# A change to a kernel

A Trainium2 kernel in raw Bass. Each change is traced through the code before it is run; then its result is given, and at the end why.

## The inputs

From the reference program:

~~~python
D_MODEL = 1024
BATCH = 1
SEQ = 512
DEPTH = 2
CHUNK = 64
Q_BLOCK = 128
N_A_LAYERS = DEPTH // 2
N_B_LAYERS = DEPTH - N_A_LAYERS
CONV_WIDTH = 31
D_FF = 4 * D_MODEL
N_HEADS = 8
QK_NOPE_DIM = 128
QK_ROPE_DIM = 64
QK_HEAD_DIM = QK_NOPE_DIM + QK_ROPE_DIM
V_HEAD_DIM = 128
Q_LORA_RANK = 384
KV_LORA_RANK = 256
ROPE_BASE = 10000.0
RMS_EPS = 1e-6
LN_EPS = 1e-5
DEPTH_2 = 1
DN_HEADS = 4
DN_HEAD_DIM = 128
DN_WIDTH = DN_HEADS * DN_HEAD_DIM
DN_QKV_WIDTH = 3 * DN_WIDTH
DN_CONV = 4
DN_CHUNK = 64
SWA_HEADS = 8
SWA_KV_HEADS = 2
SWA_HEAD_DIM = 64
SWA_GROUP = SWA_HEADS // SWA_KV_HEADS
SWA_WIDTH = SWA_HEADS * SWA_HEAD_DIM
SWA_KV_WIDTH = SWA_KV_HEADS * SWA_HEAD_DIM
WINDOW = 128
SWA_BLOCK = 128
REL_BUCKETS = 32
REL_MAX_DIST = 128
N_BRANCHES = 2
D_FF_2 = ((8 * D_MODEL // 3 + 255) // 256) * 256
D_IN = DN_QKV_WIDTH + DN_WIDTH + 2 * DN_HEADS + SWA_WIDTH + 2 * SWA_KV_WIDTH + N_BRANCHES * D_MODEL
EPS = 1e-6
_drawn_inputs = setup_inputs
def setup_inputs(seed=0):
    out = dict(first_inputs(seed))
    for name, value in second_inputs(seed + 1).items():
        if name != "x":
            out[name + "_2"] = value
    return out
def setup_inputs(seed=0):
    import zlib
    import numpy as np
    out = dict(_drawn_inputs(seed))
    spreads = {}
    factors = {'conv_b_pw1': 2.763,
     'conv_ln_b': 2.687,
     'mla_q_norm_g': 3.72,
     'attn_norm_2': 8.0,
     'dn_out_norm_2': 8.0,
     'swa_q_norm_2': 8.0,
     'swa_k_norm_2': 8.0,
     'swa_sinks_2': 200.0,
     'rel_bias_2': 23.291,
     'ffn_norm_2': 7.877}
    for name, (base, spread) in spreads.items():
        noise = np.random.default_rng([zlib.crc32(name.encode()), seed]).standard_normal(out[name].shape)
        drawn = base * np.exp(spread * noise) if base else spread * noise
        out[name] = __import__('jax').numpy.asarray(drawn.astype(out[name].dtype))
    for name, factor in factors.items():
        out[name] = (out[name] * factor).astype(out[name].dtype)
    return out
~~~

## The kernel

This version passes the check below. Parts that the changes do not touch are left out, as marked.

~~~python
import math
from contextlib import ExitStack
import concourse.bass as bass
from concourse import mybir
from concourse.alu_op_type import AluOpType as ALU
F32 = mybir.dt.float32
F32R = mybir.dt.float32r
ACT = mybir.ActivationFunctionType
AX_X = mybir.AxisListType.X
P = 128
SEQ = 512
TT = SEQ // P
D = 1024
DT = D // P
# ... lines 15 to 18 left out
PE_TAPS, POOL_TAPS = 4, 7
# ... lines 20 to 23 left out
DN_H, DN_TAPS, DN_CH = 4, 4, 64
SW_H, SW_D = 8, 64
D_FF2 = 2816
FF2_TILES = (8, 8, 6)
CW = 2048
# ... lines 29 to 32 left out
RELW = 3 * P
CONST_COLS = {}
_at = 0
for _name, _n in (("ident", P), ("ones", P), ("half_ones", P), ("inv_mask", 6 * P),
                  ("decay_mask", P), ("decay_mask_t", P), ("tri", P), ("rev", P)):
# ... lines 38 to 40 left out
COLS = {}
_at = 2
for _name, _n in (("max", 8), ("neg_max", 8), ("row_sum", 8), ("inv_sum", 8), ("sink_exp", 8),
                  ("ba", 8 * TT), ("beta", DN_H * TT), ("dt_in", DN_H * TT), ("decay", DN_H * TT),
                  ("abs_in", DN_H * TT), ("soft", DN_H * TT), ("cum", DN_H * TT), ("cum_exp", DN_H * TT),
                  ("beta_exp", DN_H * TT), ("rev_exp", DN_H * TT), ("a_log", DN_H), ("dt_bias", DN_H),
                  ("sinks", SW_H), ("a_exp", DN_H), ("state_decay", 4 * DN_H), ("rel", SW_H)):
# ... lines 48 to 52 left out
for _name, _n in (("mix_pre", 16), ("mix_post", 16), ("ffn_pre", 16), ("ffn_post", 16), ("b_pw1", 16),
                  ("b_dw", 8), ("ln_g", 8), ("ln_b", 8), ("b_pw2", 8), ("q_norm", 3), ("kv_in", 8),
                  ("kv_norm", 2), ("attn_norm", 8), ("dn_out", 1), ("ffn_norm", 8), ("swa_q", 1),
                  ("swa_k", 1), ("w_dw", 8 * TAPS), ("dn_conv", 12 * DN_TAPS)):
    VEC[_name] = _at
    _at += _n
N_VEC = _at
START, WIDTH = {}, []
for _name, _w in (("pw1", [CW] * 8), ("pw2", [CW] * 4), ("ffn_0", [CW] * 32), ("latent", [CW] * 3),
                  ("uk", [512] * 4), ("uq", [768] * 6), ("uv", [512] * 4), ("wo", [CW] * 4),
                  ("ffn_1", [CW] * 32), ("sk", [CW]), ("sq", [CW] * 2), ("sv_ba", [DT * (P + 8)]),
                  ("qkv", [CW] * 6), ("z", [CW] * 2), ("side", [1536] * 8), ("gate0", [CW] * 4),
                  ("dn", [1024] * 4),
                  ("w_out", [CW] * 4), ("ffn_2", [CW] * 30 + [1536] * 4)):
    START[_name] = len(WIDTH)
    WIDTH += _w
# ... lines 69 to 77 stand in the diff
_last = {}
for _i, (_name, _n, _r) in enumerate(STAGES):
    STAGE_NO[_name], SQUARES0[_name], READS0[_name], SQUARES[_name] = _i, _a, _b, _n
    _a += _n
    _b += _r
    _banks = (6, 7) if _name in ("swa_k0", "swa_k1", "swa_q2", "swa_q3", "dn_out1", "dn_out3") else (4, 5)
    STAT_BANKS[_name] = _banks
    ROOTS_BEFORE[_name], READS_BEFORE[_name] = _last.get(_banks, (0, 0))
# ... lines 86 to 93 stand in the diff
    found, c = [], first
    while c < last:
        n = 1
        while c + n < last and WIDTH[c + n] == WIDTH[c] and c + n not in breaks:
            n += 1
        found.append((c, n))
        c += n
    return found
def build(nc, A, out):
    ctx = ExitStack()
    with ctx:
        def sb(name, shape, dt=F32):
            return ctx.enter_context(nc.sbuf_tensor(name, shape, dt))
        def sem(name):
            return ctx.enter_context(nc.semaphore(name))
        wraw = sb("wraw", [P, 2, CW])
        whi = sb("whi", [P, 2, CW], F32R)
        wlo = sb("wlo", [P, 2, CW], F32R)
        resid = sb("resid", [P, DT, SEQ])
        xh = sb("xh", [P, DT, SEQ], F32R)
        xl = sb("xl", [P, DT, SEQ], F32R)
        hh = sb("hh", [P, DT, SEQ], F32R)
        hl = sb("hl", [P, DT, SEQ], F32R)
        Y = sb("Y", [P, DT, SEQ])
        Z = sb("Z", [P, 16, SEQ])
        E = sb("E", [P, 6, SEQ])
        SQ = sb("SQ", [P, 2, SEQ])
        NT = sb("NT", [P, 2, SEQ])
        RS = sb("RS", [P, SEQ])
# ... lines 123 to 125 left out
        ps = ctx.enter_context(nc.psum_tensor("ps", [P, 8, SEQ], F32))
# ... lines 127 to 136 left out
        ident, ones, half_ones = map(const, ("ident", "ones", "half_ones"))
        def vec(name, i=0):
            return PV[:, VEC[name] + i:VEC[name] + i + 1]
        eps_rms, eps_ln = small[:, 0:1], small[:, 1:2]
# ... lines 141 to 152 left out
        rel_scratch = nc.dram_tensor("rel_scratch", (SW_H, P, RELW), F32, kind="Internal")
        sv_tok = E[:, 4, :]
        SLOTS, UNIT0, STAT = 16, 32, 0
        UNIT_SCORE, UNIT_TURN, UNIT_OUT = (5, 4), 6, 7
# ... lines 157 to 174 left out
        HALF = SEQ // 2
        TOK = (slice(0, HALF), slice(HALF, SEQ))
        sq_half = SQ[:, :, :].rearrange("p a (h n) -> p (a h) n", n=HALF)
        presum, PRE_SUMS = NT[:, 0, :], 6
        POST = (ps[:, 4, 0:HALF], ps[:, 5, 0:HALF])
        ROWS, KK, KQ, K_TOK, V_TOK, A_TURN, W_BANK, U_BANK = 5, 2, 3, 0, 1, 5, 0, 1
        LEVEL_P, LEVEL_QR = (0, 1), (2, 3)
        WS, OUT, STATE = 4, 4, 5
        SIDE_GATE, SIDE_TERM = 6, 7
        branch_scratch = nc.dram_tensor("branch_scratch", (DT, P, SEQ), F32, kind="Internal")
        branch_pair = [E[:, 0:2, :], E[:, 2:4, :], E[:, 4:6, :], Y[:, 6:8, :]]
# ... lines 186 to 190 left out
        hi_ready, lo_ready, chunk_done = sem("hi_ready"), sem("lo_ready"), sem("chunk_done")
        pair_free = [sem("pair_free_even"), sem("pair_free_odd")]
# ... lines 193 to 196 left out
        post_sq, post_added, evac_half, half_done, post_summed, post_root, scaled, resid_half = map(
            sem, ("post_sq", "post_added", "evac_half", "half_done", "post_summed", "post_root", "scaled",
                  "resid_half"))
        pre_hi, pre_lo, q_hi, q_lo, pre_sq, pre_added, pre_summed, pre_root = map(
# ... lines 201 to 203 left out
        split_hi, split_done = sem("split_hi"), sem("split_done")
        gate_ready, taps_done, conv_ready = sem("gate_ready"), sem("taps_done"), sem("conv_ready")
        diag_ready, pe_taps_done, products_scaled, products_added = map(
            sem, ("diag_ready", "pe_taps_done", "products_scaled", "products_added"))
        mean_summed, centred = sem("mean_summed"), sem("centred")
        hidden_sq, hidden_hi, hidden_ready = map(sem, ("hidden_sq", "hidden_hi", "hidden_ready"))
        out_stored = sem("out_stored")
        tables_loaded, rows_loaded = sem("tables_loaded"), sem("rows_loaded")
        rel_summed, rel_copied, rel_stored, bias_loaded, rel_ones = map(
            sem, ("rel_summed", "rel_copied", "rel_stored", "bias_loaded", "rel_ones"))
        rotated, roped = sem("rotated"), sem("roped")
        scores_ready, max_ready, probs_ready, probs_scaled, probs_turned, probs_back, pv_done = map(
            sem, ("scores_ready", "max_ready", "probs_ready", "probs_scaled", "probs_turned", "probs_back",
                  "pv_done"))
        slot_done, slot_free, z_free, dn_sq, dn_summed, dn_root, dn_normed = map(
            sem, ("slot_done", "slot_free", "z_free", "dn_sq", "dn_summed", "dn_root", "dn_normed"))
        ba_ready, softplus_in, softplus_out, decay_ready, decay_summed, decay_exps, beta_exp_ready = map(
            sem, ("ba_ready", "softplus_in", "softplus_out", "decay_ready", "decay_summed", "decay_exps",
                  "beta_exp_ready"))
        dn_taps_done, dn_silu_ready = sem("dn_taps_done"), sem("dn_silu_ready")
        spread_ready, rows_summed, products_ready, tokens_turned = map(
            sem, ("spread_ready", "rows_summed", "products_ready", "tokens_turned"))
        row_exp_ready, diffs_ready, decays_ready, a_ready, qk_ready, qe_ready, tok_ready = map(
            sem, ("row_exp_ready", "diffs_ready", "decays_ready", "a_ready", "qk_ready", "qe_ready", "tok_ready"))
        a_turned, at_ready, level_p, level_m, level_qr, level_t, wu_ready, wu_copied = map(
            sem, ("a_turned", "at_ready", "level_p", "level_m", "level_qr", "level_t", "wu_ready", "wu_copied"))
        ws_ready, new_ready, o_ready, o_copied, state_ready = map(
            sem, ("ws_ready", "new_ready", "o_ready", "o_copied", "state_ready"))
# ... lines 232 to 237 stand in the diff
                return vec("w_dw", k * DT + 2 * h + j)
            return PV[:, bass.ds(h * 2 + (VEC["w_dw"] + k * DT + j), 1)]
        def shifted(k, j, h=0):
            t = 2 * h + j if isinstance(h, int) else h * 2 + j
            return U[:, t, k:k + SEQ] if isinstance(h, int) else U[:, bass.ds(t, 1), k:k + SEQ]
        def gated(eng, j, h=0):
            eng.wait_ge(pair_free[j % 2], h + (j // 2 + 1))
        def pair(c):
            return 2 * (c % 2)
        _p = pair(START["sv_ba"])
        sv_ba = ps[:, _p:_p + 2, 0:2 * (P + 8)].rearrange("p b (t n) -> p b t n", t=2)
        def emptied(eng, c, h=0):
            eng.wait_ge(pair_free[c % 2], h + (c // 2 + 1))
        def multiplied(eng, c, h=0):
            eng.wait_ge(chunk_done, h * 2 + (c + 1))
        def post_gain(i):
# ... lines 254 to 260 stand in the diff
            return sets
        def rs_pair(tok=slice(0, SEQ)):
# ... lines 263 to 268 stand in the diff
                p, w = c % 2, WIDTH[c]
                if c >= 2:
                    sp.wait_ge(lo_ready, h * 2 + (c - 1))
                src = A["stream"][c, :, 0:w] if isinstance(h, int) else A["stream"][bass.ds(h * 2 + c, 1), :, 0:w]
                dst = wraw[:, p, 0:w]
                if not isinstance(h, int):
                    src = src.rearrange("a p n -> p (a n)")
                sp.dma_start(dst, src).then_inc(raw_loaded[p], 16)
            sp.dma_start(K[:, 0:2 * P], A["consts"][:, 0:2 * P]).then_inc(ones_loaded, 16)
            for j in range(0, DT, 2):
                sp.dma_start(resid[:, j:j + 2, :], A["x"][:, j:j + 2, :]).then_inc(x_loaded[j // 2], 16)
            sp.dma_start(PV[:, :], A["vecs"]).then_inc(vecs_loaded, 16)
# ... lines 281 to 286 left out
            sp.dma_start(Z[:, 13:16, :], A["tables"]).then_inc(tables_loaded, 16)
            for c, n in runs(2, N_CHUNK, (START["pw2"] + 2, START["ffn_0"] + 4, START["ffn_1"] + 4)
                              + tuple(range(START["side"] + 4, START["side"] + 13))):
                if START["side"] + 4 <= c < START["side"] + 12:
                    j = c - START["side"] - 4
                    emptied(sp, START["side"] + j)
                    sp.dma_start(branch_scratch.ap()[j], RS[:, :]).then_inc(branch_stored, 16)
# ... lines 294 to 306 left out
                if c == START["ffn_1"] + 4:
                    sp.wait_ge(rel_stored, 16)
                    sp.wait_ge(resid_half, DT * (MIX1 + 1))
                    for h in range(SW_H):
                        src = bass.AP(rel_scratch, h * P * RELW + P - 1, [[RELW - 1, P], [1, 2 * P]])
# ... lines 312 to 326 left out
        def _(pool):
# ... lines 328 to 358 left out
        def _(act):
            steps = [0]
            def step(ins):
                steps[0] += 1
                ins.then_inc(act_step, 1)
                act.wait_ge(act_step, steps[0])
            def head(c, h=0):
                if isinstance(h, int) and c + 2 * h >= N_CHUNK:
                    return
                p = c % 2
                w = WIDTH[c + 2 * h] if isinstance(h, int) else CW
                act.wait_ge(raw_loaded[p], h * 16 + 16 * (c // 2 + 1))
                if c >= 2:
                    act.wait_ge(chunk_done, h * 2 + (c - 1))
                act.activation(whi[:, p, 0:w], wraw[:, p, 0:w], ACT.Copy).then_inc(hi_ready, 1)
            def square(stage, src, j=0):
                at = SQUARES0[stage] + j
                if at >= 2:
                    act.wait_ge(squares_summed, at - 1)
                act.activation(SQ[:, at % 2, :], src, ACT.Square).then_inc(squares_ready, 1)
            def root(stage, n_feat, eps):
                sums, rt = STAT_BANKS[stage]
                act.wait_ge(squares_summed, SQUARES0[stage] + SQUARES[stage])
                if READS_BEFORE[stage]:
                    act.wait_ge(root_read, READS_BEFORE[stage])
                step(act.activation(ps[:, rt, :], ps[:, sums, :], ACT.Ln, scale=1.0 / n_feat, bias=eps))
                act.activation(ps[:, rt, :], ps[:, rt, :], ACT.Exp, scale=-0.5).then_inc(root_ready, 1)
            def stats(stage, src, ready, n_feat, eps):
                for j in range(SQUARES[stage]):
# ... lines 388 to 401 stand in the diff
                    act.activation(dst(j), NT[:, (SPLIT0[name] + j) % 2, :], ACT.Copy).then_inc(split_hi, 1)
            def root_table():
                act.preload_act_table_set("natural_log_exp_and_others")
            def boundary(i):
                last = LAST[i]
                def post_square(m, half):
                    if half:
                        emptied(act, last - 3 + m)
                    else:
                        act.wait_ge(evac_half, 2 * i + m - 1)
                    s = 2 * (m - 2)
                    act.activation(sq_half[:, s:s + 2, :], Y[:, 2 * m:2 * m + 2, TOK[half]],
                                   ACT.Square).then_inc(post_sq, 1)
                def post_root_of(half):
                    act.wait_ge(post_summed, 2 * i + half + 1)
                    step(act.activation(POST[half], POST[half], ACT.Ln, scale=1.0 / D, bias=eps_rms))
                    act.activation(POST[half], POST[half], ACT.Exp, scale=-0.5).then_inc(post_root, 1)
                def high(s, j, half):
                    (name, at, hi, _), hi_sem, _, _ = pre_norms(i)[s]
                    act.wait_ge(resid_half, DT * i + DT // 2 * half + j // 2 + 1)
                    act.activation(hi[:, j, TOK[half]], resid[:, j, TOK[half]], ACT.Copy,
                                   scale=vec(name, at + j)).then_inc(hi_sem, 1)
                def pre_squares(half):
                    for m in range(DT // 2):
                        act.wait_ge(resid_half, DT * i + DT // 2 * half + m + 1)
# ... lines 427 to 462 left out
            def pre_root_of(i):
                act.wait_ge(pre_summed, i + 1)
                sums = ps[:, PRE_SUMS, :]
                step(act.activation(sums, sums, ACT.Ln, scale=1.0 / D, bias=eps_rms))
                act.activation(RS[:, :], sums, ACT.Exp, scale=-0.5).then_inc(pre_root, 1)
                if i == FFN1:
                    act.activation(ps[:, ROOT, :], sums, ACT.Exp, scale=-0.5).then_inc(root_ready, 1)
# ... lines 470 to 482 left out
            c0 = START["pw1"]
            with act.Fori(0, 4) as h:
                for j in range(2):
# ... lines 486 to 494 left out
                    for i in range(POOL_TAPS):
# ... lines 496 to 498 left out
                        act.activation(product[i].unsqueeze(1), shifted(PE_TAPS + i, j, h), ACT.Copy,
                                       scale=tap(PE_TAPS + i, j, h)).then_inc(products_scaled, 1)
# ... lines 501 to 504 left out
            base = SPLIT0["ln"]
            for j in range(DT):
# ... lines 507 to 509 left out
                step(act.activation(NT[:, (base + j) % 2, :], Y[:, j, :], ACT.Silu,
                                    scale=vec("ln_g", j), bias=vec("ln_b", j)))
                act.activation(hh[:, j, :], NT[:, (base + j) % 2, :], ACT.Copy).then_inc(split_hi, 1)
            root_table()
            c0 = START["pw2"]
            boundary(MIX0)
            def ffn(layer):
                c0 = START[f"ffn_{layer}"]
# ... lines 518 to 634 left out
            def unit_exps(u):
# ... lines 636 to 639 left out
                for h in range(2):
                    at = ps[:, UNIT_SCORE[u % 2], h * 2 * P:h * 2 * P + unit_keys(u)]
# ... lines 642 to 718 left out
            for t in range(TT):
# ... lines 720 to 744 left out
                act.activation(vb_u[par], ps[:, U_BANK, :], ACT.Copy).then_inc(wu_copied, 1)
# ... lines 746 to 749 left out
            def merge_gates(m):
                c = START["gate0"] + m
                multiplied(act, c)
                act.activation(Z[:, 4 + 2 * m:6 + 2 * m, :], ps[:, pair(c):pair(c) + 2, :],
                               ACT.Sigmoid).then_inc(pair_free[c % 2], 1)
                head(c + 2)
            act.wait_ge(o_copied, 2 * TT)
            base = SPLIT0["dn"]
            for m in range(2):
                for i in (2 * m, 2 * m + 1):
                    square(f"dn_out{i}", Z[:, i, :])
                merge_gates(m)
                root_table()
                for i in (2 * m, 2 * m + 1):
                    root(f"dn_out{i}", P, eps_rms)
                for i in (2 * m, 2 * m + 1):
                    act.wait_ge(gated_ready, i + 1)
                    act.activation(hh[:, 4 + i, :], NT[:, (base + i) % 2, :], ACT.Copy).then_inc(split_hi, 1)
# ... lines 768 to 799 stand in the diff
            def step(ins):
                steps[0] += 1
                ins.then_inc(dve_step, 1)
                dve.wait_ge(dve_step, steps[0])
            def take_root(stage):
                dve.wait_ge(root_ready, STAGE_NO[stage] + 1)
            def norm_split(name, src, gain, hi, lo, n=8, between=None):
                take_root(name)
                base = SPLIT0[name]
                def rest(j):
                    dve.wait_ge(split_hi, base + j + 1)
                    dve.tensor_tensor(lo(j), NT[:, (base + j) % 2, :], hi(j), ALU.subtract).then_inc(split_done, 1)
                for j in range(n):
                    if between:
                        between(j)
                    if base + j >= 2:
                        dve.wait_ge(split_done, base + j - 1)
                    dve.scalar_tensor_tensor(out=NT[:, (base + j) % 2, :], in0=src(j), scalar=gain(j),
                                             in1=ps[:, ROOT, :], op0=ALU.mult, op1=ALU.mult).then_inc(root_read, 1)
                    if j:
                        rest(j - 1)
                rest(n - 1)
            def boundary(i, full, evacuate):
                last = LAST[i]
# ... lines 824 to 830 left out
                def scale(j, half):
                    dve.scalar_tensor_tensor(out=Y[:, j, TOK[half]], in0=Y[:, j, TOK[half]], scalar=post_gain(i)(j),
                                             in1=POST[half], op0=ALU.mult, op1=ALU.mult).then_inc(scaled, 1)
                def add(m, half):
# ... lines 835 to 837 left out
                def low(s, j, half):
                    (name, at, hi, lo), hi_sem, lo_sem, base = pre_norms(i)[s]
                    dve.wait_ge(hi_sem, base + DT * half + j + 1)
                    dve.scalar_tensor_tensor(out=lo[:, j, TOK[half]], in0=resid[:, j, TOK[half]], scalar=vec(name, at + j),
                                             in1=hi[:, j, TOK[half]], op0=ALU.mult,
                                             op1=ALU.subtract).then_inc(lo_sem, 1)
                def weights_low(c):
                    p, w = c % 2, WIDTH[c]
                    dve.wait_ge(hi_ready, c + 1)
                    dve.wait_ge(lo_ready, c)
                    multiplied(dve, c - 2)
                    dve.tensor_tensor(wlo[:, p, 0:w], wraw[:, p, 0:w], whi[:, p, 0:w],
                                      ALU.subtract).then_inc(lo_ready, 1)
# ... lines 851 to 928 left out
            def gate(j, h=0):
                dve.wait_ge(gate_ready, h * 2 + (j + 1))
                at = j % 2
# ... lines 932 to 984 left out
                    dve.tensor_tensor(hl[:, j - 2, :], NT[:, (SPLIT0["ln"] + j - 2) % 2, :], hh[:, j - 2, :],
                                      ALU.subtract).then_inc(split_done, 1)
# ... lines 987 to 1235 left out
            def spread_decay(t):
                k0 = COLS["decay"][0] + DN_H * t
# ... lines 1238 to 1269 left out
            for t in range(TT):
                par = t % 2
                tok = slice(t * P, (t + 1) * P)
# ... lines 1273 to 1284 left out
                c0 = COLS["state_decay"][0] + 8 * par
# ... lines 1286 to 1302 left out
                for lv in range(6):
                    mask = const("inv_mask")[:, lv * P:(lv + 1) * P].unsqueeze(1).to_broadcast([P, 2, P])
                    for g in range(2):
                        hs = slice(g * HALF, (g + 1) * HALF)
                        if lv:
                            dve.wait_ge(level_p, 10 * t + 2 * lv + g - 1)
                            src = ps[:, LEVEL_P[g], 0:HALF]
                        else:
                            src = a_mat[:, hs]
# ... lines 1312 to 1340 left out
            base = SPLIT0["dn"]
            def gated_rest(i):
                dve.wait_ge(split_hi, base + i + 1)
                dve.tensor_tensor(hl[:, 4 + i, :], NT[:, (base + i) % 2, :], hh[:, 4 + i, :],
                                  ALU.subtract).then_inc(split_done, 1)
            for i in range(DN_H):
                take_root(f"dn_out{i}")
                dve.scalar_tensor_tensor(out=Z[:, i, :], in0=Z[:, i, :], scalar=vec("dn_out"),
                                         in1=ps[:, STAT_BANKS[f"dn_out{i}"][1], :],
                                         op0=ALU.mult, op1=ALU.mult).then_inc(root_read, 1)
                dve.wait_ge(root_read, READS0[f"dn_out{i}"] + 1)
                dve.wait_ge(split_done, base + i - 1)
                dve.tensor_tensor(NT[:, (base + i) % 2, :], Z[:, i, :], Z[:, 12 + i, :],
                                  ALU.mult).then_inc(gated_ready, 1)
# ... lines 1355 to 1404 stand in the diff
                n, base = SQUARES[stage], SQUARES0[stage]
                tiles = tiles or range(n)
                if ROOTS_BEFORE[stage] and tiles[0] == 0:
                    pe.wait_ge(root_ready, ROOTS_BEFORE[stage])
                for j in tiles:
# ... lines 1410 to 1422 stand in the diff
                    pe.wait_ge(pair_free[c % 2], h + c // 2)
            def passes(hi, lo, whi_, wlo_):
                return ((whi_, hi), (whi_, lo), (wlo_, hi))
            def project(c, hi, lo, h=0, k_tiles=DT, k0=0, need=None, second=None, second_need=None,
                        paired=True, midway=None, hooks={}):
                start_chunk(c, h)
                p = c % 2
                order = ([(n, k) for k in range(k_tiles) for n in range(2)] if need and paired else
                         [(n, k) for n in range(2) for k in range(k_tiles)])
                for n, k in order:
                    if midway and (n, k) == (1, 0):
                        midway()
                    if (n, k) in hooks:
                        hooks[(n, k)]()
                    if n and second:
                        hi, lo = second
                    if need and n == 0:
                        need(k)
                    if second_need and n == 1:
                        second_need(k)
                    w = slice(k * 2 * P + n * P, k * 2 * P + (n + 1) * P)
                    for q, (wt, xt) in enumerate(passes(hi, lo, whi, wlo)):
                        ins = pe.matmul(ps[:, 2 * p + n, :], wt[:, p, w], xt[:, k0 + k, :],
                                        start=k == 0 and q == 0, stop=k == k_tiles - 1 and q == 2)
                ins.then_inc(chunk_done, 1)
            def project_half(c, half, hi, lo, need=None, second=None, second_need=None, midway=None):
                if half == 0:
                    start_chunk(c)
                p = c % 2
                order = ([(n, k) for k in range(DT) for n in range(2)] if need and not second else
                         [(n, k) for n in range(2) for k in range(DT)])
                for n, k in order:
                    if midway and (n, k) == midway[0]:
                        midway[1]()
                    if n and second:
                        hi, lo = second
                    if need and n == 0:
                        need(k)
                    if second_need and n == 1:
                        second_need(k)
                    w = slice(k * 2 * P + n * P, k * 2 * P + (n + 1) * P)
                    for q, (wt, xt) in enumerate(passes(hi, lo, whi, wlo)):
                        ins = pe.matmul(half_bank(c, half)[:, n, :], wt[:, p, w], xt[:, k, TOK[half]],
                                        start=(n, k, q) == (0, 0, 0), stop=(n, k, q) == (1, DT - 1, 2))
                if half:
                    ins.then_inc(chunk_done, 1)
                elif c in LAST or c + 1 in LAST:
                    ins.then_inc(half_done, 1)
# ... lines 1471 to 1480 left out
            def boundary(i, hi, lo):
                last = LAST[i]
                sets = pre_norms(i)
                def need(s, half):
                    _, _, lo_sem, base = sets[s]
# ... lines 1486 to 1490 left out
                hi, lo = sets[0][0][2:]
                two = i == FFN0
                def pre_sums():
                    pe.wait_ge(pre_added, 2 * i + 2)
                    pe.matmul(ps[:, PRE_SUMS, :], ones, Z[:, 0, :], start=True, stop=True).then_inc(pre_summed, 1)
                for half in range(2):
                    project_half(last + 1, half, hi, lo, need=need(0, half),
                                 midway=((0, 4), lambda: post_sums(i, 1, (3, 4))) if half == 0 else None)
                    project_half(last + 2, half, hi, lo, second=sets[1][0][2:] if two else None,
                                 second_need=need(1, half) if two else None,
                                 midway=((1, 4 if two else 0), pre_sums) if half else None)
            def operand(name):
                return lambda k: pe.wait_ge(split_done, SPLIT0[name] + k + 1)
# ... lines 1504 to 1520 left out
            c0 = START["pw1"]
            project(c0, xh, xl, need=operand("mix0_pre"))
            project(c0 + 1, xh, xl)
            def taps(j, h=0, more=0):
                at = j % 2
# ... lines 1526 to 1759 left out
            def side(n):
                for i in range(side_at[0], side_at[0] + n):
                    j, r = i // 36, i % 36
                    c, p = START["side"] + j, (START["side"] + j) % 2
                    if r < 24:
# ... lines 1765 to 1768 left out
                        k, w0, bank, last, k0 = r // 3, 0, SIDE_GATE, 23, 0
                        hi, lo = xh, xl
                    else:
# ... lines 1772 to 1775 left out
                        k, w0, bank, last, k0 = r // 3 - 8, 1024, SIDE_TERM, 35, 4
                        hi, lo = hh, hl
# ... lines 1778 to 1814 left out
            for t in range(TT):
                par = t % 2
                tok = slice(t * P, (t + 1) * P)
# ... lines 1818 to 1878 left out
                for h, hp in heads:
                    if h % 2 == 0:
                        pe.wait_ge(level_t, 12 * t + 11 + h // 2)
                    up = slice(HALF + h % 2 * P, HALF + (h % 2 + 1) * P)
                    pe.matmul(ps[:, W_BANK, hp], kbe_w[par][:, hp], inverse[h // 2][:, up], start=True, stop=True)
                    ins = pe.matmul(ps[:, U_BANK, hp], inverse[h // 2][:, up], vb_u[par][:, hp], start=True, stop=True)
                ins.then_inc(wu_ready, 1)
            w_state(2 * TT - 2)
            c = START["gate0"]
            project(c, xh, xl, hooks={(0, 4): lambda: chunk_out(2 * TT - 2), (1, 0): lambda: w_state(2 * TT - 1),
                                      (1, 4): lambda: chunk_out(2 * TT - 1)})
            pe.wait_ge(state_ready, 2 * TT)
            for m in range(2):
                project(c + m + 1, xh, xl)
                for i in (2 * m, 2 * m + 1):
                    stats(f"dn_out{i}")
# ... lines 1895 to 1914 stand in the diff
    stream = np.zeros((N_CHUNK, P, CW), np.float32)
    def put(c, w):
        k, n = w.shape[0] // P, w.shape[1]
        stream[c, :, 0:k * n] = w.reshape(k, P, n).transpose(1, 0, 2).reshape(P, k * n)
    def beside(*parts):
        return np.concatenate(parts, axis=1)
    c = START["pw1"]
    w = a["conv_w_pw1"][0]
    for j in range(8):
        put(c + j, beside(w[:, j * P:(j + 1) * P], w[:, D + j * P:D + (j + 1) * P]))
    for name, w, n in (("pw2", a["conv_w_pw2"][0], 4), ("wo", a["mla_w_o"][0], 4), ("w_out", a["w_out_2"][0], 4),
# ... lines 1926 to 1949 left out
    k0, k1 = w[:, 2568:2632], w[:, 2632:2696]
# ... lines 1951 to 2001 left out
    half = ROPE // 2
# ... lines 2003 to 2021 left out
def kernel(**inputs):
# ... lines 2023 to 2027 left out
    A = {n: nc.dram_tensor(n, v.shape, F32, kind="ExternalInput").ap() for n, v in arrays.items()}
# ... lines 2029 to 2032 left out
~~~

## The check

Each version is built for the chip and then run in the instruction-level simulator with its race detector on. The run must end, and the outputs must be finite and agree with the reference within bounds. A version can fail by a data race, a semaphore race, a deadlock, NaN or inf, wrong values, a read of memory that it has not written, or a refusal by the build. The simulator fills memory that was never written with NaN and refuses most reads of bytes that still belong to an earlier tile. The race detector takes semaphore waits and drains, with what follows from them, as order. Queue order serves between TensorE's matmuls and transposes, except in the row-tile case below; on another engine it does not order a compute instruction's write after an earlier compute instruction's read, whatever the distance. It also counts as data races, when nothing orders them, two engines on one PSUM bank and 32-partition quadrant, reads included; two matmuls from different row tiles of one tiling mode into one bank and quadrant; and two Pool instructions in which different Q7 cores both read or both write the same 16 partitions, the cores being counted from each operand's start partition. A wait on an engine's compute instruction covers its earlier compute instructions. Most reads of SBUF or PSUM bytes last written under another tensor's name are refused, padding included.

## Change 1, to the kernel above

~~~diff
--- before.py
+++ after.py
@@ -69,9 +69,9 @@
 N_CHUNK = len(WIDTH)
 STAGES = ([("mix0_pre", 8, 8), ("ln", 8, 8), ("kv", 2, 2), ("q", 3, 3), ("attn2", 0, 8)]
           + [(f"swa_{n}", 1, 1) for n in ("k0", "q0", "k1", "q1", "q2", "q3")]
-          + [(f"dn_out{i}", 1, 1) for i in range(4)] + [("ffn2_pre", 8, 8)])
-MIX0, FFN0, MIX1, FFN1 = range(4)
-LAST = (START["ffn_0"] - 1, START["latent"] - 1, START["ffn_1"] - 1, START["sk"] - 1)
+          + [(f"dn_out{i}", 1, 1) for i in range(4)])
+MIX0, FFN0, MIX1, FFN1, OUT = range(5)
+LAST = (START["ffn_0"] - 1, START["latent"] - 1, START["ffn_1"] - 1, START["sk"] - 1, START["ffn_2"] - 1)
 BY_DVE = {c + i for c in LAST for i in range(3)}
 STAGE_NO, SQUARES0, READS0, SQUARES, STAT_BANKS, ROOTS_BEFORE, READS_BEFORE = {}, {}, {}, {}, {}, {}, {}
 _a = _b = 0
@@ -86,8 +86,7 @@
     _last[_banks] = (_i + 1, _b)
 SPLIT0 = {}
 _a = 0
-for _name, _n in (("mix0_pre", 8), ("ln", 8), ("kv", 2), ("q", 3), ("heads", 8), ("attn2", 8), ("swa", 4), ("dn", 4),
-                  ("merged", 8), ("ffn2_pre", 8)):
+for _name, _n in (("mix0_pre", 8), ("ln", 8), ("kv", 2), ("q", 3), ("heads", 8), ("attn2", 8), ("swa", 4), ("dn", 4)):
     SPLIT0[_name] = _a
     _a += _n
 def runs(first, last, breaks=()):
@@ -232,6 +231,7 @@
         gated_ready, merged_ready, side_gate, side_clamped, side_gated, branch_stored, branch_loaded = map(
             sem, ("gated_ready", "merged_ready", "side_gate", "side_clamped", "side_gated", "branch_stored",
                   "branch_loaded"))
+        merged_hi, gate_scaled, hidden_raw = map(sem, ("merged_hi", "gate_scaled", "hidden_raw"))
         block = ctx.enter_context(nc.Block())
         def tap(k, j, h=0):
             if isinstance(h, int):
@@ -254,7 +254,8 @@
             name, at = (("mix_post", 0), ("ffn_post", 0), ("mix_post", DT), ("ffn_post", DT))[i]
             return lambda j: vec(name, at + j)
         def pre_norms(i):
-            first = (("ffn_pre", 0, xh, xl), ("kv_in", 0, xh, xl), ("ffn_pre", DT, xh, xl), ("attn_norm", 0, hh, hl))[i]
+            first = (("ffn_pre", 0, xh, xl), ("kv_in", 0, xh, xl), ("ffn_pre", DT, xh, xl), ("attn_norm", 0, hh, hl),
+                     ("ffn_norm", 0, xh, xl))[i]
             sets = [(first, pre_hi, pre_lo, 2 * DT * i)]
             if i == FFN0:
                 sets.append((("mix_pre", DT, hh, hl), q_hi, q_lo, 0))
@@ -263,6 +264,18 @@
             return RS[:, tok].unsqueeze(1).to_broadcast([P, 2, tok.stop - tok.start])
         def half_bank(c, half):
             return ps[:, pair(c) + half, :].rearrange("p (n t) -> p n t", n=2)
+        def gate_and_value(c):
+            banks = ps[:, pair(c):pair(c) + 2, :]
+            if c < START["ffn_2"] + 2:
+                return banks[:, :, 0:HALF], banks[:, :, HALF:SEQ]
+            return banks[:, 0:1, :], banks[:, 1:2, :]
+        def in_form(c, t):
+            return t.rearrange("p (a n) -> p a n", n=HALF if c < START["ffn_2"] + 2 else SEQ)
+        def gated_blocks():
+            c0, k0 = START["ffn_2"], 0
+            for n in FF2_TILES:
+                yield c0, n, k0
+                c0, k0 = c0 + n + 4, k0 + n
         @block.sync
         def _(sp):
             def load(c, h=0):
@@ -388,14 +401,6 @@
                     ready(j)
                     square(stage, src(j), j)
                 root(stage, n_feat, eps)
-            def square_pair(stage, src, c, m):
-                if m < 3:
-                    head(c + 2)
-                emptied(act, c)
-                for j in (2 * m, 2 * m + 1):
-                    square(stage, src[:, j, :], j)
-                if m == 3:
-                    head(c + 2)
             def split_heads(name, dst, n=8, j0=0):
                 for j in range(j0, j0 + n):
                     act.wait_ge(root_read, READS0[name] + j + 1)
@@ -768,32 +773,64 @@
             merge_gates(2)
             merge_gates(3)
             for m in range(4):
-                multiplied(act, START["dn"] + m)
-                head(START["dn"] + m + 2)
+                c = START["dn"] + m
+                multiplied(act, c)
+                if m < 3:
+                    head(c + 2)
                 act.wait_ge(merged_ready, m + 1)
-                for j in (2 * m, 2 * m + 1):
-                    act.activation(xh[:, j, :], Y[:, j, :], ACT.Copy).then_inc(split_hi, 1)
+                act.activation(xh[:, 2 * m:2 * m + 2, :], ps[:, pair(c):pair(c) + 2, :], ACT.Copy).then_inc(merged_hi, 1)
+                if m == 3:
+                    head(c + 2)
             root_table()
-            for m in range(4):
-                multiplied(act, START["w_out"] + m)
-                square_pair("ffn2_pre", resid, START["w_out"] + m, m)
-            root("ffn2_pre", D, eps_rms)
-            split_heads("ffn2_pre", lambda j: xh[:, j, :])
-            def gated_block(c0, n, b=0):
+            def out_boundary():
+                last = LAST[OUT]
+                (name, at, hi, _), hi_sem, _, _ = pre_norms(OUT)[0]
+                def added(m, half):
+                    if m < 2 or half:
+                        emptied(act, last - 3 + m)
+                    else:
+                        act.wait_ge(resid_half, DT * OUT + m - 1)
+                def high(j, half):
+                    added(j // 2, half)
+                    act.activation(hi[:, j, TOK[half]], resid[:, j, TOK[half]], ACT.Copy,
+                                   scale=vec(name, at + j)).then_inc(hi_sem, 1)
+                def pre_square(m, tok):
+                    act.activation(Z[:, 2 * m:2 * m + 2, tok], resid[:, 2 * m:2 * m + 2, tok],
+                                   ACT.Square).then_inc(pre_sq, 1)
+                for m in range(2):
+                    if m:
+                        head(last - 1 + m)
+                    added(m, 0)
+                    pre_square(m, slice(0, SEQ))
+                added(2, 0)
+                pre_square(2, TOK[0])
+                act.wait_ge(half_done, 2 * OUT + 2)
+                for j in range(DT):
+                    high(j, 0)
+                pre_square(3, TOK[0])
+                head(last + 1)
+                added(2, 1)
+                pre_square(2, TOK[1])
+                head(last + 2)
+                for j in range(DT):
+                    high(j, 1)
+                pre_square(3, TOK[1])
+            out_boundary()
+            head(START["ffn_2"] + 2)
+            pre_root_of(OUT)
+            for c0, n, k0 in gated_blocks():
                 for j in range(n):
                     c = c0 + j
-                    p = c % 2
-                    multiplied(act, c, b * 6)
-                    act.activation(Z[:, p, :], ps[:, 2 * p, :], ACT.Silu).then_inc(gate_ready, 1)
-                    head(c + 2, b * 6)
-                    emptied(act, c, b * 6)
-                    act.activation(hh[:, j, :], Z[:, 2 + p, :], ACT.Copy).then_inc(hidden_hi, 1)
+                    gate, value = gate_and_value(c)
+                    act.wait_ge(gate_scaled, k0 + j + 1)
+                    act.activation(gate, gate, ACT.Silu).then_inc(gate_ready, 1)
+                    if c > START["ffn_2"]:
+                        head(c + 2)
+                    act.wait_ge(hidden_raw, k0 + j + 1)
+                    act.activation(in_form(c, hh[:, j, :]), value, ACT.Copy).then_inc(hidden_hi, 1)
                 for j in range(n, n + 4):
-                    multiplied(act, c0 + j, b * 6)
-                    head(c0 + j + 2, b * 6)
-            with act.Fori(0, 2) as b:
-                gated_block(START["ffn_2"], 8, b)
-            gated_block(START["ffn_2"] + 24, FF2_TILES[2])
+                    multiplied(act, c0 + j)
+                    head(c0 + j + 2)
         @block.vector
         def _(dve):
             steps = [0]
@@ -1355,50 +1392,83 @@
                 if i:
                     gated_rest(i - 1)
             gated_rest(DN_H - 1)
-            def merged_low(m):
-                for j in (2 * m, 2 * m + 1):
-                    dve.wait_ge(split_hi, SPLIT0["merged"] + j + 1)
-                    dve.tensor_tensor(xl[:, j, :], Y[:, j, :], xh[:, j, :], ALU.subtract).then_inc(split_done, 1)
             for m in range(4):
                 c = START["dn"] + m
-                z = Z[:, 4 + 2 * m:6 + 2 * m, :]
+                term, p = ps[:, pair(c):pair(c) + 2, :], c % 2
                 emptied(dve, START["gate0"] + m)
                 multiplied(dve, c)
-                dve.tensor_tensor(z, ps[:, pair(c):pair(c) + 2, :], z, ALU.mult).then_inc(pair_free[c % 2], 1)
-                emptied(dve, c)
+                step(dve.tensor_tensor(term, term, Z[:, 4 + 2 * m:6 + 2 * m, :], ALU.mult))
                 dve.wait_ge(branch_loaded, 16 * (DT // 2))
-                dve.tensor_tensor(Y[:, 2 * m:2 * m + 2, :], z, branch_pair[m], ALU.add).then_inc(merged_ready, 1)
-                if m:
-                    merged_low(m - 1)
-            merged_low(3)
-            def add_output(c, m, h=0):
-                multiplied(dve, c, h)
+                dve.tensor_tensor(term, term, branch_pair[m], ALU.add).then_inc(merged_ready, 1)
+                dve.wait_ge(merged_hi, m + 1)
+                dve.tensor_tensor(xl[:, 2 * m:2 * m + 2, :], term, xh[:, 2 * m:2 * m + 2, :],
+                                  ALU.subtract).then_inc(pair_free[p], 1)
+            def add_output(c, m):
+                multiplied(dve, c)
                 r = resid[:, 2 * m:2 * m + 2, :]
                 dve.tensor_tensor(r, r, ps[:, pair(c):pair(c) + 2, :], ALU.add).then_inc(pair_free[c % 2], 1)
-            for m in range(4):
-                add_output(START["w_out"] + m, m)
-            for m in range(4):
-                emptied(dve, START["w_out"] + m)
-            norm_split("ffn2_pre", lambda j: resid[:, j, :], lambda j: vec("ffn_norm", j),
-                       lambda j: xh[:, j, :], lambda j: xl[:, j, :])
-            def gated_block(c0, n, b=0, base=0):
+            def out_boundary():
+                last = LAST[OUT]
+                (name, at, hi, lo), hi_sem, lo_sem, base = pre_norms(OUT)[0]
+                def weights_low(c):
+                    p, w = c % 2, WIDTH[c]
+                    dve.wait_ge(hi_ready, c + 1)
+                    dve.wait_ge(lo_ready, c)
+                    multiplied(dve, c - 2)
+                    dve.tensor_tensor(wlo[:, p, 0:w], wraw[:, p, 0:w], whi[:, p, 0:w],
+                                      ALU.subtract).then_inc(lo_ready, 1)
+                def add_half(m, half):
+                    c = last - 3 + m
+                    if half:
+                        multiplied(dve, c)
+                    else:
+                        dve.wait_ge(half_done, 2 * OUT + m - 1)
+                    r = resid[:, 2 * m:2 * m + 2, TOK[half]]
+                    dve.tensor_tensor(r, r, half_bank(c, half), ALU.add).then_inc(
+                        pair_free[c % 2] if half else resid_half, 1)
+                def low(j, half):
+                    dve.wait_ge(hi_sem, base + DT * half + j + 1)
+                    dve.scalar_tensor_tensor(out=lo[:, j, TOK[half]], in0=resid[:, j, TOK[half]], scalar=vec(name, at + j),
+                                             in1=hi[:, j, TOK[half]], op0=ALU.mult,
+                                             op1=ALU.subtract).then_inc(lo_sem, 1)
+                add_output(last - 3, 0)
+                add_output(last - 2, 1)
+                weights_low(last)
+                add_half(2, 0)
+                add_half(3, 0)
+                for j in range(DT):
+                    low(j, 0)
+                add_half(2, 1)
+                weights_low(last + 1)
+                add_half(3, 1)
+                weights_low(last + 2)
+                for j in range(DT):
+                    low(j, 1)
+                for half in range(2):
+                    dve.wait_ge(pre_sq, DT * OUT + 4 + 2 * half)
+                    for n in (4, 2, 1):
+                        ins = dve.tensor_tensor(Z[:, 0:n, TOK[half]], Z[:, 0:n, TOK[half]], Z[:, n:2 * n, TOK[half]],
+                                                ALU.add)
+                        if n > 1:
+                            step(ins)
+                    ins.then_inc(pre_added, 1)
+            out_boundary()
+            dve.wait_ge(pre_root, OUT + 1)
+            for c0, n, k0 in gated_blocks():
                 for j in range(n):
                     c = c0 + j
-                    p = c % 2
-                    dve.wait_ge(gate_ready, b * 8 + (8 + base + j + 1))
-                    dve.tensor_tensor(Z[:, 2 + p, :], ps[:, 2 * p + 1, :], Z[:, p, :],
-                                      ALU.mult).then_inc(pair_free[p], 1)
-                    dve.wait_ge(hidden_hi, b * 8 + (base + j + 1))
-                    dve.tensor_tensor(hl[:, j, :], Z[:, 2 + p, :], hh[:, j, :], ALU.subtract).then_inc(hidden_ready, 1)
+                    gate, value = gate_and_value(c)
+                    root, scaled_value = in_form(c, RS[:, :]), in_form(c, Z[:, 2 + c % 2, :])
+                    multiplied(dve, c)
+                    dve.tensor_tensor(gate, gate, root, ALU.mult)
+                    dve.tensor_tensor(scaled_value, value, root, ALU.mult).then_inc(gate_scaled, 1)
+                    dve.wait_ge(gate_ready, DT + k0 + j + 1)
+                    dve.tensor_tensor(value, scaled_value, gate, ALU.mult).then_inc(hidden_raw, 1)
+                    dve.wait_ge(hidden_hi, k0 + j + 1)
+                    dve.tensor_tensor(in_form(c, hl[:, j, :]), value, in_form(c, hh[:, j, :]),
+                                      ALU.subtract).then_inc(pair_free[c % 2], 1)
                 for m in range(4):
-                    c = c0 + n + m
-                    multiplied(dve, c, b * 6)
-                    r = resid[:, 2 * m:2 * m + 2, :]
-                    dve.tensor_tensor(r, r, ps[:, pair(c):pair(c) + 2, :], ALU.add).then_inc(pair_free[c % 2], 1)
-            dve.wait_ge(split_done, SPLIT0["ffn2_pre"] + DT)
-            with dve.Fori(0, 2) as b:
-                gated_block(START["ffn_2"], 8, b)
-            gated_block(START["ffn_2"] + 24, FF2_TILES[2], 0, 16)
+                    add_output(c0 + n + m, m)
         @block.tensor
         def _(pe):
             def stats(stage, weights=ones, tiles=None):
@@ -1410,13 +1480,6 @@
                     pe.wait_ge(squares_ready, base + j + 1)
                     pe.matmul(ps[:, STAT_BANKS[stage][0], :], weights, SQ[:, (base + j) % 2, :], start=j == 0,
                               stop=j == n - 1).then_inc(squares_summed, 1)
-            def post_stats(stage, m):
-                if m < 3 and m:
-                    stats(stage, tiles=range(2 * m - 2, 2 * m))
-                if m == 3:
-                    stats(stage, tiles=range(6, DT))
-            def late_stats(stage, m):
-                return (lambda: stats(stage, tiles=range(4, 6))) if m == 3 else None
             def start_chunk(c, h=0):
                 pe.wait_ge(lo_ready, h * 2 + (c + 1))
                 if c >= 2:
@@ -1895,20 +1958,25 @@
             project(c + 3, xh, xl)
             for m in range(4):
                 project(START["dn"] + m, hh, hl, k_tiles=4, k0=4, need=operand("dn") if m == 0 else None)
-            for m in range(4):
-                project(START["w_out"] + m, xh, xl, need=operand("merged") if m == 0 else None,
-                        midway=late_stats("ffn2_pre", m))
-                post_stats("ffn2_pre", m)
-            pe.wait_ge(split_done, SPLIT0["ffn2_pre"] + 1)
-            def gated_block(c0, n, b=0, base=0):
-                for j in range(n):
-                    project(c0 + j, xh, xl, b * 6, need=operand("ffn2_pre") if j == 0 and base == 0 else None)
+            c = START["w_out"]
+            project(c, xh, xl, need=lambda k: emptied(pe, START["dn"] + k // 2))
+            project(c + 1, xh, xl)
+            project_half(c + 2, 0, xh, xl)
+            project_half(c + 3, 0, xh, xl)
+            project_half(c + 2, 1, xh, xl)
+            project_half(c + 3, 1, xh, xl)
+            def pre_sums():
+                pe.wait_ge(pre_added, 2 * OUT + 2)
+                pe.matmul(ps[:, PRE_SUMS, :], ones, Z[:, 0, :], start=True, stop=True).then_inc(pre_summed, 1)
+            _, _, lo_sem, base = pre_norms(OUT)[0]
+            for half in range(2):
+                project_half(c + 4, half, xh, xl, need=lambda k: pe.wait_ge(lo_sem, base + DT * half + k + 1))
+                project_half(c + 5, half, xh, xl, midway=((1, 0), pre_sums) if half else None)
+            for c0, n, k0 in gated_blocks():
+                for j in range(0 if k0 else 2, n):
+                    project(c0 + j, xh, xl)
                 for m in range(4):
-                    project(c0 + n + m, hh, hl, b * 6, k_tiles=n, need=(lambda k: pe.wait_ge(
-                        hidden_ready, b * 8 + (32 + base + k + 1))) if m == 0 else None)
-            with pe.Fori(0, 2) as b:
-                gated_block(START["ffn_2"], 8, b)
-            gated_block(START["ffn_2"] + 24, FF2_TILES[2], 0, 16)
+                    project(c0 + n + m, hh, hl, k_tiles=n, need=(lambda k: emptied(pe, c0 + k)) if m == 0 else None)
 def pack(inputs):
     import numpy as np
     a = {n: np.asarray(v) for n, v in inputs.items()}
~~~

### Trace

1. The diff in order.
 - Constants: `STAGES` loses `ffn2_pre`, `OUT=4` is added, and `LAST` gains `START["ffn_2"]-1`. `BY_DVE` thereby gains three chunks. `SPLIT0` loses `merged` and `ffn2_pre`.
 - Semaphores `merged_hi`, `gate_scaled`, `hidden_raw` are added.
 - Helpers: a fifth `pre_norms` entry, `gate_and_value`, `in_form`, `gated_blocks`.
 - ACT: `square_pair` goes. The dn loop reads PSUM pairs into `xh`. `out_boundary` writes Z[0:8] and `xh`; `pre_root_of(OUT)` writes bank 6 and RS. The gated loop is unrolled.
 - DVE: the merge is done in PSUM; new `out_boundary` with `weights_low`, `add_half`, `low`; the gated block scales by RS.
 - PE: `post_stats` goes; half-token projections around w_out; bank 6 for sums.

2. Merge loop. DVE multiplies `term` in PSUM under `step`, adds the branch, and increments `merged_ready`. ACT waits `merged_ready >= m+1`, copies to `xh`, and increments `merged_hi`. DVE then subtracts and increments `pair_free`. The two engines alternate on the pair's banks, and `multiplied(dve, c)` holds DVE off until PE is done. PE waits `emptied(pe, START["dn"] + k // 2)` before reading `xh`/`xl`, which covers k=0..7 with m=0..3. This part is ordered.

3. Half counts. Earlier boundaries leave `half_done` at 8 (two chunks each for four boundaries) if the old form holds. `add_half(2, 0)` waits 2*4+2-1=9 and `add_half(3, 0)` waits 10. `project_half` increments for `c in LAST or c + 1 in LAST`, that is last-1 and last, so the values match. `resid_half` starts at 32; ACT waits 33 for m=2 and 34 for m=3, and DVE makes exactly those two increments. The counts agree.

4. Chunk heads on ACT, the other counter that the new code re-derives. Let last = `START["w_out"]+3`, and note that dn has four chunks directly before w_out, so w_out = dn+4.
 - `merge_gates(3)` calls `head(c + 2)` with c = gate0+3. That is gate0+5 = dn+1.
 - The dn loop, m=0,1,2: head(dn+2), head(dn+3), head(dn+4) = head(last-3).
 - m=3: head(dn+5) = head(last-2).
 - `out_boundary`: `for m in range(2): if m: head(last - 1 + m)`. For m=0 nothing is called; for m=1 it is head(last).
 - Later come head(last+1), head(last+2), then `head(START["ffn_2"] + 2)` = head(last+3).
 The chunk last-1, which is w_out+2, appears in no call. Is it headed elsewhere? The printed ACT code runs without a gap from `merge_gates(2)` to the end of the engine's block, and only `root_table()` stands between the dn loop and `out_boundary()`. The removed `square_pair` made that call: at m=0 its `head(c + 2)` with c = w_out gave w_out+2. Its removal takes that call away and nothing replaces it.

5. Consequence in semaphore values. Each head adds one to `hi_ready`, so head(last-2) leaves last-1. The next call, head(last), waits `chunk_done >= last-1`, which PE reaches after w_out and w_out+1, and raises `hi_ready` to last rather than last+1. ACT goes on to `added(1, 0)` and `pre_square(1, ...)`, then stops at `added(2, 0)`, which is `act.wait_ge(resid_half, 33)`.

6. DVE side. After `add_output(last - 3, 0)` and `add_output(last - 2, 1)` it runs `weights_low(last)`, whose first line is `dve.wait_ge(hi_ready, c + 1)` = last+1. Only `add_half(2, 0)`, which follows on this queue, would raise `resid_half` to 33. The next ACT increment of `hi_ready` is head(last+1), behind `added(2, 0)`. So ACT waits for DVE, and DVE waits for ACT. No other visible engine raises either count.

7. Could the first-trip values be offset by an extra earlier head? The passing code used the same sequence up to dn+5, and `weights_low` there too waits `hi_ready >= c+1`; an extra increment would contradict the one-head-per-chunk pattern of `head(c + 2)`. The cycle stands.

8. Side effect on chunk last-1. Its low part is made by Pool in left-out lines. If Pool waits only on `hi_ready`, head(last) could satisfy it, and Pool would read `wraw[last-1 parity]` although ACT never waited on that parity's `raw_loaded`. Its low part would then be made against the `whi` of an earlier chunk, since no head wrote this one's. What Pool waits on cannot be seen, so this stays possible only.

9. Remaining places, briefly.
 - RS: the side store's reads of RS precede `pre_root_of(OUT)` through `branch_loaded`, assuming the unseen reload waits on the store; the deciding lines are left out.
 - Bank 6: PE writes it after `pre_added >= 2*OUT+2`, behind the dn_out roots on ACT and their DVE reads.
 - Z[0:8]: `emptied(act, last - 3)` covers DVE's earlier reads of the gate tiles.
 - Gated block: DVE scales gate and value, ACT applies Silu after `gate_scaled`, DVE multiplies after `gate_ready`, ACT copies after `hidden_raw`, and DVE subtracts after `hidden_hi`. The two never hold a bank together, which matters because the Trainium skill's PSUM page makes same bank and quadrant access by two engines an error, reads included.
 - `value = scaled_value * gate` takes one PSUM input and one from SBUF. That respects the same page's limit of one PSUM tensor input for a VectorE instruction. `gate * root` and the final subtract also take one PSUM input each.
 - `gate_ready` counts: eight from pw1, then DT+k0+j+1; consistent.
 - `hh` reuse by the second block follows `multiplied(dve, c)`, hence the earlier down projections on PE.
 - Algebra: RS is per token, so scaling after the up projection is equivalent.

10. Weighing. The missing head for w_out+2 leaves `hi_ready` one short on every schedule, and ACT at `resid_half` 33 and DVE at `hi_ready` last+1 block each other. That is certain from printed lines. What Pool does with chunk last-1 rests on unseen lines. The forecast is a deadlock.

Verdict before the run: it deadlocks (chance of passing: 4 in 100).

### Result

The version deadlocked.

~~~text
DeadlockException: Deadlock detected!
simulate(): machine quiescent with 6 timeline(s) still parked — deadlock:
  Core 0: ACT waits for DVE, DVE waits for ACT.
  The program has branches, so an instruction said to be still to come may never run.
  Core 0: ACT is stuck at I-2905 (Activation, kernel.py:798): resid_half (Sem127) is 32 and must be >= 33. DVE I-6041 (TensorTensor, kernel.py:1427) would add 1, but comes 2 instructions after I-6038, where DVE is stuck; 1 more instruction would add to it.
  Core 0: DVE is stuck at I-6038 (EventSemaphore, just before kernel.py:1418): hi_ready (Sem102) is 128 and must be >= 129. ACT I-2926 (Activation, kernel.py:386) would add 1, but comes 12 instructions after I-2905, where ACT is stuck; 33 more instructions would add to it.
  Core 0: PE is stuck at I-13847 (EventSemaphore, just before kernel.py:1528): lo_ready (Sem103) is 128 and must be >= 129. PL I-851 (TensorTensor, kernel.py:346) would add 1, but comes 1 instruction after I-849, where PL is stuck; 6 more instructions would add to it.
  Core 0: SP is stuck at I-15831 (FusedRegOps, just before kernel.py:289): lo_ready (Sem103) is 128 and must be >= 129. PL I-851 (TensorTensor, kernel.py:346) would add 1, but comes 1 instruction after I-849, where PL is stuck; 6 more instructions would add to it.
  Core 0: PL is stuck at I-849 (RegisterAlu, just before kernel.py:346): hi_ready (Sem102) is 128 and must be >= 132. ACT I-2926 (Activation, kernel.py:386) would add 1, but comes 12 instructions after I-2905, where ACT is stuck; 33 more instructions would add to it.
~~~

## Trying a fix

Step 4 names the fault: `if m:` drops `head(last - 1)`, chunk 127, as `last` is 128. ACT's `hi_ready` therefore stands at 128 where DVE's `weights_low(last)` needs 129, while ACT's `resid_half` is 32 of 33. The repair must make that call before `head(last)`; the other printed heads follow in sequence.

~~~diff
--- before.py
+++ after.py
@@ -799,6 +799,5 @@
                                    ACT.Square).then_inc(pre_sq, 1)
                 for m in range(2):
-                    if m:
-                        head(last - 1 + m)
+                    head(last - 1 + m)
                     added(m, 0)
                     pre_square(m, slice(0, SEQ))
~~~

`head(last - 1)` waits only for chunk 125, which PE finishes without it, so `hi_ready` reaches 129 after `head(last)` and DVE can run `add_half(2, 0)`. It also restores the wait on chunk 127's load. No further count changes. The new risk is what the deadlock hid: the half-token work, the reuse of `RS` and bank 6, and the unrolled gated blocks. Their printed counts and waits agree; the unprinted store and load lines leave some doubt. Chance of passing: 83 in 100.

The patched version passed the check.

The run confirms that head(127) removes the cycle, with no second fault on the simulated schedule; no chip run was made. The patch cures the fault and gives up no part of the change. The forecast's "waits only for chunk 125" is false: `head` also waits for `raw_loaded[p]`, chunk 127's load, as the forecast itself says later. The unprinted store and load lines are covered only by the pass.

## Why change 1 failed

The code gives the rule: `hi_ready` counts one increment per chunk, in order, and its waits are absolute. One omitted head therefore leaves the count one short for later waits of the form `c + 1`, whatever the timing. The next head's increment can let such a wait through for the wrong chunk; where that next head stands behind the wait, nothing does. Before the change, `square_pair` kept this with `head(c + 2)` at c = w_out. A chip would hang too, since the Trainium skill's page "Debugging Trainium Hangs" lists an unsatisfiable set of semaphore waits as a cause of hangs (chip not run).

The trace in hindsight. The forecast was right. Step 4 decided it, by listing the `head` calls and finding w_out+2 in none; the counts of steps 5 and 6 hold.

The message settles step 7: no extra earlier head made up the count. It partly settles step 8, which rested on left-out Pool lines. Pool waits for 132 and `lo_ready` is 128, which indicates that chunk 127 passed on head(128)'s increment. No race was reported, and whether Pool has its own load wait stays unseen. The patched version lacks that hazard as far as `hi_ready` goes, because head(127) precedes head(128). Step 9's RS ordering also rested on left-out lines; the patched version's pass reports no race there.

To carry over. When a change removes a helper that also issues a pipeline step, here `square_pair` with its `head(c + 2)`, list the chunk number of every remaining call across the seam and check that none is skipped. Then compare the running count with each absolute wait that follows, and see whether the increment that meets it is the one for its own chunk.
